# Earlier weight prefetch around the branch and output projections, low-part weight splits moved to the Pool engine for the middle section, and re-timed waits and norm steps in the feed-forward tail

A Trainium2 kernel in raw Bass, reviewed for correctness before it was run.

## The reference

~~~python
import math
import jax, jax.numpy as jnp
from jax import lax
import numpy as np
D_MODEL = 1024
BATCH = 1
SEQ = 1024
DEPTH = 1
CONV_WIDTH = D_MODEL // 2
CONV_K = 3
N_HEADS = 4
HEAD_DIM = D_MODEL // 16
V_DIM = 2 * HEAD_DIM
ATTN_WIDTH = N_HEADS * V_DIM
N_BRANCH = 2
D_FF = 4 * D_MODEL
Q_BLOCK = 128
EPS = 1e-6
IN_WIDTH = 3 * CONV_WIDTH + 3 * ATTN_WIDTH + N_BRANCH * D_MODEL
kernel_name = "hybrid_shortconv_diffattn_alibi_encoder"
def rmsnorm(x, g):
    xf = x.astype(jnp.float32)
    y = xf * lax.rsqrt(jnp.mean(xf * xf, axis=-1, keepdims=True) + EPS)
    return (y * g.astype(jnp.float32)).astype(x.dtype)
def alibi_slopes():
    i = jnp.arange(1, N_HEADS + 1, dtype=jnp.float32)
    return jnp.exp2(-8.0 * i / N_HEADS)
def diff_attention(q1, q2, k1, k2, v, lam):
    b, h, s, _ = q1.shape
    nb = s // Q_BLOCK
    scale = HEAD_DIM ** -0.5
    slopes = alibi_slopes()
    kpos = jnp.arange(s, dtype=jnp.float32)
    def to_blocks(q):
        return q.reshape(b, h, nb, Q_BLOCK, HEAD_DIM).transpose(2, 0, 1, 3, 4)
    starts = jnp.arange(nb, dtype=jnp.int32) * Q_BLOCK
    def block(args):
        q1b, q2b, start = args
        qpos = (start + jnp.arange(Q_BLOCK, dtype=jnp.int32)).astype(jnp.float32)
        bias = -slopes[:, None, None] * jnp.abs(qpos[:, None] - kpos[None, :])
        s1 = jnp.einsum('bhqd,bhkd->bhqk', q1b, k1).astype(jnp.float32) * scale + bias
        s2 = jnp.einsum('bhqd,bhkd->bhqk', q2b, k2).astype(jnp.float32) * scale + bias
        a = jax.nn.softmax(s1, axis=-1) - lam * jax.nn.softmax(s2, axis=-1)
        return jnp.einsum('bhqk,bhkv->bhqv', a.astype(v.dtype), v)
    o = lax.map(block, (to_blocks(q1), to_blocks(q2), starts))
    return o.transpose(1, 2, 0, 3, 4).reshape(b, h, s, V_DIM)
def mixing_block(u, w_in, b_gate, conv_w, w_conv_out, lambda_qk, subln_g,
                 w_attn_out, w_o, lam_init):
    b, s, _ = u.shape
    proj = u @ w_in
    cw, aw = CONV_WIDTH, ATTN_WIDTH
    offs = [cw, 2 * cw, 3 * cw, 3 * cw + aw, 3 * cw + 2 * aw, 3 * cw + 3 * aw]
    hc, bc, cc, q, k, v, gates = jnp.split(proj, offs, axis=-1)
    inner = cc * hc
    pad = jnp.pad(inner, ((0, 0), (CONV_K // 2, CONV_K // 2), (0, 0)))
    conv = pad[:, 0:s] * conv_w[0]
    for tap in range(1, CONV_K):
        conv = conv + pad[:, tap:tap + s] * conv_w[tap]
    y_conv = (bc * conv) @ w_conv_out
    q = q.reshape(b, s, N_HEADS, 2, HEAD_DIM)
    k = k.reshape(b, s, N_HEADS, 2, HEAD_DIM)
    q1 = q[:, :, :, 0].transpose(0, 2, 1, 3)
    q2 = q[:, :, :, 1].transpose(0, 2, 1, 3)
    k1 = k[:, :, :, 0].transpose(0, 2, 1, 3)
    k2 = k[:, :, :, 1].transpose(0, 2, 1, 3)
    vh = v.reshape(b, s, N_HEADS, V_DIM).transpose(0, 2, 1, 3)
    lq = lambda_qk.astype(jnp.float32)
    lam = (jnp.exp(jnp.sum(lq[0] * lq[1])) - jnp.exp(jnp.sum(lq[2] * lq[3]))
           + lam_init)
    o = diff_attention(q1, q2, k1, k2, vh, lam)
    o = rmsnorm(o, subln_g) * (1.0 - lam_init)
    o = o.transpose(0, 2, 1, 3).reshape(b, s, ATTN_WIDTH)
    y_attn = o @ w_attn_out
    g = jax.nn.sigmoid((gates + b_gate.reshape(-1)).astype(jnp.float32))
    g = g.reshape(b, s, N_BRANCH, D_MODEL)
    merged = (g[:, :, 0] * y_conv + g[:, :, 1] * y_attn).astype(u.dtype)
    return merged @ w_o
def setup_inputs(seed: int = 0) -> dict:
    key = jax.random.key(seed)
    ks = jax.random.split(key, 12)
    f32 = jnp.float32
    n = lambda k, shp: jax.random.normal(k, shp, dtype=f32)
    return {
        "x": n(ks[0], (BATCH, SEQ, D_MODEL)),
        "w_in": n(ks[1], (DEPTH, D_MODEL, IN_WIDTH)) * D_MODEL ** -0.5,
        "b_gate": 0.01 * n(ks[2], (DEPTH, N_BRANCH, D_MODEL)),
        "conv_w": n(ks[3], (DEPTH, CONV_K, CONV_WIDTH)) * CONV_K ** -0.5,
        "w_conv_out": n(ks[4], (DEPTH, CONV_WIDTH, D_MODEL)) * CONV_WIDTH ** -0.5,
        "lambda_qk": 0.1 * n(ks[5], (DEPTH, 4, HEAD_DIM)),
        "subln_g": 1.0 + 0.02 * n(ks[6], (DEPTH, V_DIM)),
        "w_attn_out": n(ks[7], (DEPTH, ATTN_WIDTH, D_MODEL)) * ATTN_WIDTH ** -0.5,
        "w_o": n(ks[8], (DEPTH, D_MODEL, D_MODEL)) * D_MODEL ** -0.5,
        "norm_g": 1.0 + 0.02 * n(ks[9], (DEPTH, 4, D_MODEL)),
        "w_ff1": n(ks[10], (DEPTH, D_MODEL, D_FF)) * D_MODEL ** -0.5,
        "w_ff2": n(ks[11], (DEPTH, D_FF, D_MODEL)) * D_FF ** -0.5,
    }
def reference(x, w_in, b_gate, conv_w, w_conv_out, lambda_qk, subln_g,
              w_attn_out, w_o, norm_g, w_ff1, w_ff2):
    h = x
    for l in range(DEPTH):
        lam_init = 0.8 - 0.6 * math.exp(-0.3 * l)
        u = rmsnorm(h, norm_g[l, 0])
        m = mixing_block(u, w_in[l], b_gate[l], conv_w[l], w_conv_out[l],
                         lambda_qk[l], subln_g[l], w_attn_out[l], w_o[l], lam_init)
        h = h + rmsnorm(m, norm_g[l, 1])
        u = rmsnorm(h, norm_g[l, 2])
        f = jnp.square(jax.nn.relu(u @ w_ff1[l])) @ w_ff2[l]
        h = h + rmsnorm(f, norm_g[l, 3])
    return h
_drawn_inputs = setup_inputs
def setup_inputs(seed=0):
    import zlib
    import numpy as np
    out = dict(_drawn_inputs(seed))
    spreads = {}
    factors = {'b_gate': 8.0, 'subln_g': 5.575}
    for name, (base, spread) in spreads.items():
        noise = np.random.default_rng([zlib.crc32(name.encode()), seed]).standard_normal(out[name].shape)
        drawn = base * np.exp(spread * noise) if base else spread * noise
        out[name] = __import__('jax').numpy.asarray(drawn.astype(out[name].dtype))
    for name, factor in factors.items():
        out[name] = (out[name] * factor).astype(out[name].dtype)
    return out
~~~

## The kernel before

This version passed the check below.

Parts that the change does not touch are left out, as marked.

~~~python
from contextlib import ExitStack
import concourse.bass as bass
from concourse import mybir
ALU = mybir.AluOpType
ACT = mybir.ActivationFunctionType
F32 = mybir.dt.float32
F32R = mybir.dt.float32r
P = 128
D = 1024
S = 1024
KT = D // P
TT = S // P
HALF = 512
NH = S // HALF
CONV_K = 3
CT = D // 2 // P
HEADS = 4
HD = D // 16
QB = S // P
FF = 4 * D
FFC = 4
CHUNKS = FF // P // FFC
EPS = 1e-6
LAM_INIT = 0.8 - 0.6
SCALE = HD ** -0.5
SLOPES = [2.0 ** (-8.0 * (h + 1) / HEADS) for h in range(HEADS)]
RING = 2
PAR_G = 0
PAR_B = PAR_G + 4 * KT
PAR_C = PAR_B + 2 * KT
PAR_S = PAR_C + CONV_K * CT
NPAR = PAR_S + 1
COL_H, COL_B, COL_C = 0, CT * P, 2 * CT * P
COL_Q = 3 * CT * P
COL_K = COL_Q + HEADS * P
COL_V = COL_K + HEADS * P
COL_G = COL_V + HEADS * P
def steps(text):
    return [(word[:-1], int(word[-1])) for word in text.split()]
TURN = steps("C7 q0 O0 q1 T7 TL7 k0 AV1 k1 v0 O1 v1 S0 h0 VT0 X0 M0 C0 h1 S1 X1 T0 M1 TL0 C1 c0 S2 X2 T1 M2 "
             "TL1 C2 c1 S3 X3 b0 T2 M3 TL2 C3 b1 S4 X4 g0 T3 M4 TL3 C4 g1 AV0 S5 X5 T4 M5 TL4 C5 g2 S6 X6 T5 "
             "M6 TL5 C6 g3 S7 X7 T6 M7 TL6")
FROM_LAST_HEAD = steps("C7 O0 T7 TL7 AV1 O1")
FIRST_TURN = [x for x in TURN if x not in FROM_LAST_HEAD]
AFTER = [steps("C7 g0 O0 g1 T7 TL7 ZS0 g2 AV1 ZS1 g3 O1 ZS2"), steps("ZS3 OS0 g0 OS1 g1 OS2 g2 OS3 g3")]
PANELS = ["q", "k", "v", "h", "c", "b", "g"]
GATE_PANELS = 2
HEAD_PANELS = len(PANELS) - 1 + GATE_PANELS
HEAD_UNITS = 2 * HEAD_PANELS
GATE_TURNS = 2 * KT // GATE_PANELS
TB = {x: n for n, x in enumerate([x for x in FIRST_TURN if x[0] in ("VT", "T", "AV", "O")]
                                 + [x for x in FROM_LAST_HEAD if x[0] in ("T", "AV", "O")])}
TB_USES = len(TB)
def laced(units, side):
    return [x for n, unit in enumerate(units) for x in [unit] + side.get(n, [])]
def half_chunk(c, h):
    return [("F1", c, h, j) for j in range(FFC)] + [("F2", c, h, k) for k in range(KT)]
def mid_norms(h, first_u, per_unit):
    side = {n: [] for n in range(first_u + KT // per_unit)}
    side[0] = [("MS", h)]
    for n in range(KT // 2 + 1):
        if n > 0:
            side[n + 1] += [("Q", h, 2 * n - 2), ("Q", h, 2 * n - 1)]
        side[n + 1] += [("R", h, 2 * n), ("R", h, 2 * n + 1)] if n < KT // 2 else [("HS", h)]
    for n in range(KT):
        side[first_u + n // per_unit].append(("U", h, n))
    return side
MIDDLE = (laced([("W", n) for n in range(KT)], mid_norms(0, KT - 2, 4))
          + laced(half_chunk(0, 0), mid_norms(1, 2 * KT - 8, 2)) + half_chunk(0, 1))
TILES_HALF = TT // NH
LAST = CHUNKS - 1
_side = {n: [("YQ", 0, 2 * n), ("YQ", 0, 2 * n + 1)] for n in range(KT // 2)}
_side[4] = [("YN", 0)] + [("Y", 0, k) for k in range(KT // 2)]
_side[5] = [("Y", 0, k) for k in range(KT // 2, KT)]
for _k in range(KT):
    _side.setdefault(min(5 + _k, 11), []).insert(0 if _k < KT - 1 else 1, ("YQ", 1, _k))
for _t in range(TILES_HALF):
    _side[(6, 8, 10, 11)[_t]].append(("YT", 0, _t))
END = half_chunk(LAST, 0) + laced(half_chunk(LAST, 1), _side) + [("YN", 1)] + [("Y", 1, k) for k in range(KT)]
FF_BANKS = (0, 1, 6, 7)
RES_BANKS = (2, 3, 5)
SUM_BANK = 4
PASSES = ((0, 0), (0, 1), (1, 0))
def unit_of(i, kind, n, after=False):
    if after:
        return i * (2 * GATE_PANELS) + (2 * HEADS * (len(PANELS) - 1) + n)
    return i * HEAD_UNITS + (2 * PANELS.index(kind) + n)
def panel_of(i, kind, n, after=False, ahead=0):
# ... lines 89 to 95 left out
def build(nc, x, w_in, b_gate, conv_w, w_conv_out, lambda_qk, subln_g, w_attn_out, w_o, norm_g,
          w_ff1, w_ff2, out):
    ctx = ExitStack()
    def sb(name, shape, dt=F32, scope=None):
        return (scope or ctx).enter_context(nc.sbuf_tensor(name, shape, dt))
    def sem(name):
        return ctx.enter_context(nc.semaphore(name))
    with ctx:
# ... lines 104 to 157 left out
        psum = ctx.enter_context(nc.psum_tensor("psum", [P, 8, HALF], F32))
        SB, TBK = 2, 6
        gates = nc.dram_tensor("gates_scratch", [2, KT, P, S], F32, kind="Internal").ap()
# ... lines 161 to 245 left out
        P_BR = HEADS * (len(PANELS) - 1) + 2 * KT
        P_WO = P_BR + KT
        P_FF = P_WO + NH * KT
        FF_PANELS = FFC + KT // 2
        P_LOOP = P_FF + (NH - 1) * FF_PANELS
        P_END = P_LOOP + (LAST + NH) * FF_PANELS
        GATE_UNITS = 2 * GATE_PANELS
        FF1_UNITS, FF2_UNITS = NH * FFC, NH * KT
        FF_UNITS = FF1_UNITS + FF2_UNITS
        BANKS = len(FF_BANKS)
# ... lines 256 to 259 left out
        def wait(eng, semaphore, value):
            if not isinstance(value, int) or value > 0:
                eng.wait_ge(semaphore, value)
        def ff_panel(c, h, kind, n):
            return (P_FF if c == 0 else P_LOOP + LAST * FF_PANELS) + h * FF_PANELS + (n if kind == "F1" else FFC + n // 2)
        block = ctx.enter_context(nc.Block())
        @block.sync
        def _(sp):
            def load(panel, slot, *pairs):
                wait(sp, w_split, panel - (RING - 1))
                for dst, src in pairs:
                    sp.dma_start(dst, src).then_inc(w_landed[slot], 32 // len(pairs))
            def w_in_panel(panel, slot, column):
                load(panel, slot, (w_raw[slot][:], w_in_t.rearrange("p k (b c) -> p k b c", c=P)
                                   [:, :, bass.ds(column, 1)].rearrange("p k b c -> p k (b c)")))
# ... lines 275 to 279 left out
            for h in range(NH):
                for t in range(h * TT // NH, (h + 1) * TT // NH):
                    sp.dma_start(xn[:, t], x_tiles[:, t]).then_inc(x_landed[t], 16)
                head_panels(0, [h])
            head_panels(0, range(NH, HEAD_PANELS))
            with sp.Fori(1, HEADS) as i:
                head_panels(i, range(HEAD_PANELS))
            with sp.Fori(HEADS, GATE_TURNS) as i:
                for g in range(GATE_PANELS):
                    w_in_panel(i * GATE_PANELS + (P_BR - 2 * KT + g), g % RING, i * GATE_PANELS + (COL_G // P + g))
            def branch_panels(i):
                for j in range(RING):
                    cols = bass.ds(i * (RING * P) + j * P, P)
                    load(i * RING + (P_BR + j), j, (w_raw[j][:, 0:CT], w_co_t[:, :, cols]),
                         (w_raw[j][:, CT:KT], w_ao_t[:, :, cols]))
                    for h in range(NH):
                        if isinstance(i, int):
                            sp.wait_ge(gate_stored[h], 16 * (KT + i * RING + j + 1))
                        sp.wait_ge(br_read, i * (4 * RING) + 4 * j + 2 * h + 2)
                        sp.dma_start(gate_in[h][:], gates[:, bass.ds(i * RING + j, 1), :, half_cols[h]]
                                     .rearrange("b o p c -> p (b o) c")).then_inc(gate_landed[h], 16)
            branch_panels(0)
            for h in range(NH):
                sp.wait_ge(gate_stored[h], 16 * 2 * KT)
            with sp.Fori(1, KT // RING) as i:
                branch_panels(i)
            for h in range(NH):
                with sp.Fori(0, KT // RING) as i:
                    for j in range(RING):
                        load(i * RING + (P_WO + h * KT + j), j,
                             (w_raw[j][:], w_o_t[:, :, bass.ds(i * (RING * P) + j * P, P)]))
                        if h == 0:
                            sp.wait_ge(br_done, 4 * KT)
                            sp.dma_start(x2[:, bass.ds(i * RING + j, 1)], x_tiles[:, bass.ds(i * RING + j, 1)]
                                         ).then_inc(x2_landed, 16)
            def ff_panels(c, first):
                for j in range(FFC):
                    load(first + j, j % RING, (w_raw[j % RING][:], w1_t[:, :, bass.ds(c * (FFC * P) + j * P, P)]))
                for j in range(KT // 2):
                    slot = (FFC + j) % RING
                    load(first + (FFC + j), slot,
                         (w_raw[slot][:].rearrange("p (k d) c -> p k (d c)", d=2),
                          w2_t[:, bass.ds(c * FFC, FFC), j * 2 * P:(j + 1) * 2 * P]))
            for h in range(NH):
# ... lines 324 to 328 left out
            for b in range(2):
                for t in range(TILES_HALF):
                    if b == 0:
                        sp.wait_ge(ost1_act, t + 1)
                    else:
                        sp.wait_ge((ost1_act, ost1_vec)[t % 2], (TILES_HALF, 0)[t % 2] + t // 2 + 1)
                    sp.dma_start(out_tiles[:, TILES_HALF + t, half_cols[b]], ost1[t][:, half_cols[b]]
                                 ).then_inc(stored1, 16)
            sp.wait_ge(stored0, 16 * TILES_HALF)
            sp.wait_ge(stored1, 16 * 2 * TILES_HALF)
        @block.gpsimd
        def _(pool):
            nc.gpsimd.memset(ident[:], 1.0).then_inc(setup, 1)
            pool.wait_ge(setup, 1)
            nc.gpsimd.affine_select(out=ident[:], in_=ident[:], compare_op=ALU.is_equal, fill=0.0, base=0,
                                    pattern=[[-1, P]], channel_multiplier=1).then_inc(setup, 1)
            nc.gpsimd.memset(ones[:], 1.0).then_inc(setup, 1)
            nc.gpsimd.iota(table[:], [[-1, 2 * S - P]], base=S - P, channel_multiplier=1,
                           allow_small_or_imprecise_dtypes=True).then_inc(setup, 1)
            nc.gpsimd.memset(inner[:], 0.0).then_inc(setup, 1)
            pool.wait_ge(wo_done, 1)
            for h in range(NH):
                nc.gpsimd.memset(ssq[h][:], 0.0).then_inc(msq_added, 1)
            pool.wait_ge(msq_added, NH)
            for h in range(NH):
                with pool.Fori(0, KT // RING) as i:
                    for j in range(RING):
                        pool.wait_ge(msq_ready, i * RING + (h * KT + j + 1))
                        pool.wait_ge(msq_added, i * RING + (h * KT + j + 2))
                        nc.gpsimd.tensor_tensor(ssq[h][:], ssq[h][:], relu[j][:], ALU.add).then_inc(msq_added, 1)
            for t in range(TILES_HALF):
                pool.wait_ge(ost0_ready, 2 * (t + 1))
                nc.gpsimd.dma_start(out_tiles[:, t], ost0[:]).then_inc(stored0, 16)
        @block.tensor
        def _(pe):
            pe.sem_inc(m_ready, 2)
            def product(bank, stat, moving, kts):
                terms = [(kt, a, b) for kt in kts for a, b in PASSES]
                for t, (kt, a, b) in enumerate(terms):
                    mm = nc.tensor.matmul(bank, stat(a, kt), moving(b, kt), start=(t == 0),
                                          stop=(t == len(terms) - 1))
                return mm
            pe.wait_ge(par_landed, 16 * 5)
            pe.wait_ge(setup, 3)
            nc.tensor.transpose(psum[:, 7, 0:NPAR], par_rows[:], ident[0:NPAR, 0:NPAR]).then_inc(par_t, 1)
            def turn_x(h):
                pe.wait_ge(xn_ready, (h + 1) * (TT // NH))
                for kt in range(KT):
                    n = h * KT + kt
# ... lines 378 to 382 left out
            def walk(i, steps, after=False):
                for kind, n in steps:
                    if kind in PANELS:
                        h = n % NH
                        panel, slot, _ = panel_of(i, kind, n, after)
                        if h == 0:
                            pe.wait_ge(w_split, panel + 1)
                        if kind == "q":
                            wait(pe, gate_ready, i * GATE_UNITS - (1 - h))
# ... lines 392 to 405 left out
                        product(psum[:, h], lambda a, kt: w_hl[slot][a][:, kt],
                                lambda b, kt: act_hl[b][:, kt, half_cols[h]], range(KT)).then_inc(proj_done, 1)
                    elif kind == "S":
                        if n == 0:
# ... lines 410 to 420 left out
                    elif kind in ("VT", "T"):
                        if kind == "VT":
                            pe.wait_ge(vt_ready, i * 2 + 2)
                        else:
                            pe.wait_ge(a_ready, i * QB + (n + 1 if n < 7 else 0))
                        wait(pe, tb_free, tb_use(i, kind, n))
                        src = vt if kind == "VT" else e[0]
# ... lines 428 to 454 left out
            pe.wait_ge(gate_ready, GATE_TURNS * GATE_UNITS)
            pe.wait_ge(zlo_ready, CT)
            pe.wait_ge(olo_ready, HEADS)
            with pe.Fori(0, KT // RING) as i:
                for j in range(RING):
                    pe.wait_ge(w_split, i * RING + (P_BR + j + 1))
                    for h in range(NH):
                        for br in range(2):
                            pe.wait_ge(br_read, i * (4 * RING) + (4 * j + 2 * h + br + 1))
                            src = (z_hl, o_hl)[br]
                            product(psum[:, 2 * h + br], lambda a, kt: w_hl[j][a][:, CT * br + kt],
                                    lambda b, kt: src[b][:, kt, half_cols[h]], range(CT)).then_inc(br_done, 1)
            pe.wait_ge(br_read, 4 * KT + 4)
            pe.wait_ge(merged_ready, NH * KT)
            def w_o_unit(slot, panel, number, h):
                pe.wait_ge(w_split, panel + 1)
                pe.wait_ge(m_ready, number + 1)
                product(psum[:, slot], lambda a, kt: w_hl[slot][a][:, kt],
                        lambda b, kt: act_hl[b][:, kt, half_cols[h]], range(KT)).then_inc(wo_done, 1)
            with pe.Fori(0, KT // RING) as i:
                for j in range(RING):
                    w_o_unit(j, i * RING + (P_WO + j), i * RING + j, 0)
            def ff1_unit(bank, slot, h):
                product(psum[:, bank], lambda a, kt: w_hl[slot][a][:, kt],
                        lambda b, kt: act_hl[b][:, kt, half_cols[h]], range(KT)).then_inc(ff_done, 1)
            def ff2_unit(bank, slot, dd, h):
                product(psum[:, bank], lambda a, kt: w_hl[slot][a][:, 2 * kt + dd],
                        lambda b, kt: f_hl[b][:, kt, half_cols[h]], range(FFC)).then_inc(ff_done, 1)
            def square_sum(n):
                pe.wait_ge(sq_ready, n + 1)
                nc.tensor.matmul(psum[:, SUM_BANK], ones[:], sq[n % 2][:], start=(n % KT == 0),
                                 stop=(n % KT == KT - 1)).then_inc(sq_summed, 1)
            def walk2(items):
                for kind, *where in items:
                    if kind == "W":
                        n, = where
                        w_o_unit(n % RING, P_WO + KT + n, KT + n, 1)
                    elif kind == "MS":
                        h, = where
                        pe.wait_ge(msq_added, NH + KT * (h + 1))
                        wait(pe, dev_ready, 2 * h)
                        nc.tensor.matmul(psum[:, SUM_BANK], ones[:], ssq[h][:], start=True, stop=True
                                         ).then_inc(msum_done, 1)
                    elif kind == "R":
                        h, kt = where
                        n = h * KT + kt
                        if n == 0:
                            pe.wait_ge(x2_landed, 16 * TT)
                        wait(pe, h_sum_ready, n - 2)
                        for t in range(4):
# ... lines 505 to 512 left out
                    elif kind == "F1":
                        c, h, j = where
                        panel = ff_panel(c, h, "F1", j)
                        pe.wait_ge(w_split, panel + 1)
                        if c + h == 0:
                            if j < NH:
                                pe.wait_ge(m_ready, 2 + NH * KT - 1 + j)
                        else:
                            pe.wait_ge(acc_done, c * FF2_UNITS + h * KT - BANKS + j + 1)
                        if c == 0 and j == 0:
                            pe.wait_ge(u2_ready, (h + 1) * KT)
                        ff1_unit(FF_BANKS[j % BANKS], panel % RING, h)
                    elif kind == "F2":
                        c, h, k = where
                        panel = ff_panel(c, h, "F2", k)
                        if k % 2 == 0:
                            pe.wait_ge(w_split, panel + 1)
                        if k == 0:
                            pe.wait_ge(f_ready, c * FF1_UNITS + (h + 1) * FFC)
                        if k < BANKS:
                            pe.wait_ge(relu_done, c * FF1_UNITS + h * FFC + k + 1)
                        else:
                            pe.wait_ge(acc_done, c * FF2_UNITS + h * KT + k - BANKS + 1)
                        ff2_unit(FF_BANKS[k % BANKS], panel % RING, k % 2, h)
                    elif kind == "YQ":
                        h, kt = where
                        if kt == 0:
                            pe.wait_ge(dev_ready, 2 * NH + h)
                        square_sum((NH + h) * KT + kt)
                    elif kind == "YT":
                        _, t = where
                        pe.wait_ge(y_ready, KT)
                        wait(pe, ost0_ready, 2 * t)
# ... lines 546 to 549 left out
                    elif kind == "Y" and where[0] == 1:
                        _, kt = where
                        if kt == 0:
                            pe.wait_ge(acc_done, CHUNKS * FF2_UNITS)
                            pe.wait_ge(ost0_ready, 2 * TILES_HALF)
                            pe.wait_ge(dev_ready, 3 * NH)
                        pe.wait_ge(y_ready, KT + kt + 1)
# ... lines 557 to 561 left out
            with pe.Fori(1, LAST) as i:
                for j in range(FFC):
                    pe.wait_ge(w_split, i * FF_PANELS + (P_LOOP + j + 1))
                    for h in range(NH):
                        u = NH * j + h
                        if u < BANKS:
                            pe.wait_ge(acc_done, i * FF2_UNITS - BANKS + u + 1)
                        else:
                            pe.wait_ge(relu_done, i * FF1_UNITS + (u - BANKS + 1))
                        ff1_unit(FF_BANKS[u % BANKS], j % RING, h)
                for j in range(KT // 2):
                    pe.wait_ge(w_split, i * FF_PANELS + (P_LOOP + FFC + j + 1))
                    for dd in range(2):
                        for h in range(NH):
                            u = 4 * j + 2 * dd + h
                            if u < NH:
                                pe.wait_ge(f_ready, i * FF1_UNITS + (FF1_UNITS - 1 + h))
                            if u < BANKS:
                                pe.wait_ge(relu_done, i * FF1_UNITS + (FF1_UNITS - BANKS + u + 1))
                            else:
                                pe.wait_ge(acc_done, i * FF2_UNITS + (u - BANKS + 1))
                            ff2_unit(FF_BANKS[u % BANKS], (FFC + j) % RING, dd, h)
            walk2(END)
        @block.scalar
        def _(act):
# ... lines 587 to 589 left out
            act.dma_start(lqk[:].rearrange("p n c -> p (n c)"),
                          lambda_qk.rearrange("l n c -> l (n c)").to_broadcast([P, 4 * HD])).then_inc(par_landed, 16)
            def split_hi(panel, slot, turns):
                act.wait_ge(w_landed[slot], turns * 32 + 32)
                nc.scalar.activation(w_hl[slot][0][:], w_raw[slot][:], ACT.Copy).then_inc(w_hi, 1)
# ... lines 595 to 620 left out
            def walk(i, steps, after=False):
                for kind, n in steps:
                    if kind in PANELS:
# ... lines 624 to 641 left out
                        elif kind == "g":
# ... lines 643 to 648 left out
                            act.dma_start(one(gates.rearrange("b k p s -> p (b k) s"), i * GATE_PANELS + n // 2)
                                          [:, half_cols[h]], staging[h][:]).then_inc(gate_stored[h], 16)
                        if h == 1:
                            split_hi(*panel_of(i, kind, n, after, RING))
# ... lines 653 to 661 left out
                    elif kind == "AV":
                        wait(act, o_scaled, i * 2 - n)
                        act.wait_ge(tb_done, tb_use(i, kind, n) + 1)
                        nc.scalar.activation(dev[:], psum[:, TBK], ACT.Square).then_inc(osq_ready, 1)
                    elif kind == "O":
                        act.wait_ge(tb_done, tb_use(i, kind, n) + 1)
# ... lines 668 to 686 left out
            with act.Fori(0, KT // RING) as i:
                for j in range(RING):
                    act.wait_ge(br_done, i * (4 * RING) + (4 * j + 4))
                    split_hi(i * RING + (P_BR + j + RING), j, i + (P_BR + j + RING) // RING)
            def w_o_square(slot, number):
                act.wait_ge(wo_done, number + 1)
                act.wait_ge(msq_added, number + 1)
                nc.scalar.activation(relu[slot][:], psum[:, slot], ACT.Square).then_inc(msq_ready, 1)
            def split_next(panel):
                if panel + RING < P_END:
                    split_hi(panel + RING, panel % RING, panel // RING + 1)
            with act.Fori(0, KT // RING) as i:
                for j in range(RING):
                    w_o_square(j, i * RING + j)
                    split_hi(i * RING + (P_WO + j + RING), j, i + (P_WO + j + RING) // RING)
            def relu_squared_unit(bank, unit, hidden, slot, next_split=None):
                act.wait_ge(ff_done, unit + 1)
                wait(act, f_ready, hidden - 1)
                nc.scalar.activation(relu[slot][:], psum[:, bank], ACT.Relu).then_inc(relu_done, 1)
                if next_split:
                    next_split()
                act.wait_ge(relu_done, hidden + 1)
                nc.scalar.activation(relu[slot][:], relu[slot][:], ACT.Square).then_inc(relu_squared, 1)
            def deviation(n):
                wait(act, rstd_ready, n)
                nc.scalar.activation(dev[:], psum[:, SUM_BANK], ACT.Sqrt, bias=eps, scale=1.0 / D
                                     ).then_inc(dev_ready, 1)
            def walk2(items):
                for kind, *where in items:
                    if kind == "W":
                        n, = where
                        w_o_square(n % RING, KT + n)
# ... lines 719 to 736 left out
                    elif kind == "F1":
                        c, h, j = where
                        if c + h + j == 0:
                            act.wait_ge(msq_added, NH + NH * KT)
                        relu_squared_unit(FF_BANKS[j % BANKS], c * FF_UNITS + h * (FFC + KT) + j,
                                          c * FF1_UNITS + h * FFC + j, j % 2,
                                          lambda: split_next(ff_panel(c, h, "F1", j)))
                    elif kind == "F2":
                        c, h, k = where
                        if k % 2 == 1:
                            act.wait_ge(ff_done, c * FF_UNITS + h * (FFC + KT) + FFC + k + 1)
                            split_next(ff_panel(c, h, "F2", k))
                    elif kind == "YQ":
                        h, kt = where
                        act.wait_ge(acc_done, LAST * FF2_UNITS + h * KT + kt + 1)
                        squares((NH + h) * KT + kt, acc[:, h, kt])
                    elif kind == "YN":
                        h, = where
                        act.wait_ge(sq_summed, (NH + h + 1) * KT)
                        deviation(2 * NH + h)
                    elif kind == "YT":
                        _, t = where
# ... lines 759 to 762 left out
            with act.Fori(1, LAST) as i:
                for j in range(FF_PANELS):
# ... lines 765 to 771 left out
                    else:
                        act.wait_ge(ff_done, i * FF_UNITS + (FF1_UNITS + 4 * (j - FFC) + 4))
                        split_hi(*nxt)
            walk2(END)
# ... lines 776 to 782 left out
        def _(dve):
            vec = nc.vector
            def lo_part(dst_hl, idx, src, semaphore, gain=None):
                hi, lo = dst_hl[0][idx].bitcast(F32), dst_hl[1][idx]
                if gain is None:
                    return vec.tensor_tensor(lo, src, hi, ALU.subtract).then_inc(semaphore, 1)
                return vec.scalar_tensor_tensor(out=lo, in0=src, scalar=gain, in1=hi, op0=ALU.mult,
                                                op1=ALU.subtract).then_inc(semaphore, 1)
            def split_lo(panel, slot):
                dve.wait_ge(w_hi, panel + 1)
                vec.tensor_tensor(w_hl[slot][1][:], w_raw[slot][:], w_hl[slot][0][:].bitcast(F32), ALU.subtract
                                  ).then_inc(w_split, 1)
            vec.memset(eps, EPS).then_inc(vec_setup, 1)
            dve.wait_ge(par_landed, 16 * 5)
# ... lines 797 to 942 left out
            with dve.Fori(0, KT // RING) as i:
                for j in range(RING):
                    for h in range(NH):
                        n = NH * j + h
                        for br in range(2):
                            if br == 0:
                                dve.wait_ge(gate_landed[h], i * (16 * RING) + 16 * (j + 1))
                            dve.wait_ge(br_done, i * (4 * RING) + (2 * n + br + 1))
                            vec.scalar_tensor_tensor(out=prod[br][:], in0=gate_in[h][:, br], scalar=1.0,
                                                     in1=psum[:, 2 * h + br], op0=ALU.add, op1=ALU.mult
                                                     ).then_inc(br_read, 1)
                            if br == 1 and h == 1:
                                split_lo(i * RING + (P_BR + j + RING), j)
                        dve.wait_ge(br_read, i * (4 * RING) + (4 + 2 * n + 2))
                        vec.tensor_tensor(prod[2][:], prod[0][:], prod[1][:], ALU.add).then_inc(merge_steps, 1)
                        hi = one(act_hl[0], i * RING + j)[:, half_cols[h]]
                        lo = one(act_hl[1], i * RING + j)[:, half_cols[h]]
                        dve.wait_ge(merge_steps, i * (4 * RING) + (2 * n + 1))
                        vec.tensor_scalar(hi, prod[2][:], 0.5, None, ALU.mult).then_inc(merge_steps, 1)
                        dve.wait_ge(merge_steps, i * (4 * RING) + (2 * n + 2))
                        vec.scalar_tensor_tensor(out=lo, in0=prod[2][:], scalar=0.5, in1=hi.bitcast(F32),
                                                 op0=ALU.mult, op1=ALU.subtract).then_inc(merged_ready, 1)
            def w_o_copy(slot, number, kt, h):
                dve.wait_ge(msq_ready, number + 1)
                vec.tensor_scalar(one(m, kt)[:, half_cols[h]], psum[:, slot], 1.0, None, ALU.mult
                                  ).then_inc(m_ready, 1)
            def split_next(panel):
                if panel + RING < P_END:
                    split_lo(panel + RING, panel % RING)
# ... lines 972 to 979 left out
            def scale_by(out_ap, in_ap, norm, kt, semaphore):
                col = PAR_G + norm * KT + kt
                vec.scalar_tensor_tensor(out=out_ap, in0=in_ap, scalar=par[:, col:col + 1], in1=rstd[:],
                                         op0=ALU.mult, op1=ALU.mult).then_inc(semaphore, 1)
            def split_f(slot, hidden, j, h):
                dve.wait_ge(relu_squared, hidden + 1)
                vec.tensor_copy(f_hl[0][:, j, half_cols[h]], relu[slot][:]).then_inc(fhi_ready, 1)
                dve.wait_ge(fhi_ready, hidden + 1)
                lo_part(f_hl, (slice(None), j, half_cols[h]), relu[slot][:], f_ready)
            def walk2(items):
                for kind, *where in items:
                    if kind == "W":
                        n, = where
                        w_o_copy(n % RING, KT + n, n, 1)
                        split_next(P_WO + KT + n)
                    elif kind == "MS":
                        h, = where
                        inverse(2 * h)
                    elif kind == "R":
                        h, kt = where
                        n = h * KT + kt
                        span = m[:, kt, half_cols[h]]
                        if kt == 0:
                            dve.wait_ge(m_ready, 2 + (h + 1) * KT)
                        scale_by(span, span, 1, kt, m_scaled)
                        dve.wait_ge(m_scaled, n + 1)
                        dve.wait_ge(res_done, n + 1)
                        vec.tensor_tensor(span, psum[:, RES_BANKS[n % 3]], span, ALU.add).then_inc(h_sum_ready, 1)
                    elif kind == "HS":
                        h, = where
# ... lines 1010 to 1015 left out
                            for s in range(2):
                                dve.wait_ge(gate_stored[s], 16 * 2 * KT)
                        wait(dve, u2_ready, n - 1)
                        scale_by(staging[n % 2][:], m[:, kt, half_cols[h]], 2, kt, u2_scaled)
                        for k in ([kt - 1] if kt > 0 else []) + ([kt] if kt == KT - 1 else []):
                            dve.wait_ge(u2_hi, h * KT + k + 1)
                            lo_part(act_hl, (slice(None), k, half_cols[h]), staging[k % 2][:], u2_ready)
                    elif kind == "F1":
                        c, h, j = where
                        split_next(ff_panel(c, h, "F1", j))
                        split_f(j % 2, c * FF1_UNITS + h * FFC + j, j, h)
                    elif kind == "F2":
                        c, h, k = where
                        dve.wait_ge(ff_done, c * FF_UNITS + h * (FFC + KT) + FFC + k + 1)
                        bank = psum[:, FF_BANKS[k % BANKS]]
                        if c == 0:
                            vec.tensor_copy(acc[:, h, k], bank).then_inc(acc_done, 1)
                        else:
                            dve.wait_ge(acc_done, c * FF2_UNITS)
                            vec.tensor_tensor(acc[:, h, k], bank, acc[:, h, k], ALU.add).then_inc(acc_done, 1)
                        if k % 2 == 1:
                            split_next(ff_panel(c, h, "F2", k))
                    elif kind == "YN":
                        h, = where
                        inverse(2 * NH + h)
                        dve.wait_ge(acc_done, LAST * FF2_UNITS + (h + 1) * KT)
                    elif kind == "Y":
                        h, kt = where
                        scale_by(acc[:, h, kt], acc[:, h, kt], 3, kt, y_scaled)
                        dve.wait_ge(y_scaled, h * KT + kt + 1)
                        span = m[:, kt, half_cols[h]]
                        vec.tensor_tensor(span, span, acc[:, h, kt], ALU.add).then_inc(y_ready, 1)
                    elif kind == "YT":
                        _, t = where
                        dve.wait_ge(yt_done[0], t + 1)
                        wait(dve, stored0, 16 * t)
                        vec.tensor_copy(ost0[:, HALF:D], psum[:, 3]).then_inc(ost0_ready, 1)
            walk2(MIDDLE)
            with dve.Fori(1, LAST) as i:
                for j in range(FF_PANELS):
                    nxt = (i * FF_PANELS + (P_LOOP + j + RING), j % RING)
                    if j < FFC:
                        for h in range(NH):
                            split_f(h, i * FF1_UNITS + (NH * j + h), j, h)
                            if h == 1:
                                split_lo(*nxt)
                    else:
                        for dd in range(2):
                            for h in range(NH):
                                u = 4 * (j - FFC) + 2 * dd + h
                                dve.wait_ge(ff_done, i * FF_UNITS + (FF1_UNITS + u + 1))
                                dve.wait_ge(acc_done, i * FF2_UNITS)
                                span = acc[:, h, 2 * (j - FFC) + dd]
# ... lines 1069 to 1076 left out
NAMES = ["x", "w_in", "b_gate", "conv_w", "w_conv_out", "lambda_qk", "subln_g", "w_attn_out", "w_o", "norm_g",
         "w_ff1", "w_ff2"]
def kernel(**inputs):
# ... lines 1080 to 1084 left out
    for name in NAMES:
        a = np.ascontiguousarray(inputs[name])
        arrays[f"in_{name}"] = a
        args.append(nc.dram_tensor(f"in_{name}", a.shape, mybir.dt.from_np(a.dtype), kind="ExternalInput").ap())
    args.append(nc.dram_tensor("out_0", (1, S, D), F32, kind="ExternalOutput").ap())
# ... lines 1090 to 1093 left out
~~~

## The change

The change aims to shorten engine stalls between the branch merge, the output projection and the feed-forward chunks. SP loads branch panels 42 to 47 and `w_o` panels 48 and 49 one turn earlier. Pool takes over the low-part split of panels 58 to 81, so the Vector engine is free for norms and evacuation. The tensor engine starts the first output-projection half and each half-chunk's first `F2` product on narrower waits, and the closing norm separates squaring (`YS`) from summing (`YQ`).

~~~diff
--- before.py
+++ after.py
@@ -54,8 +54,10 @@
 def laced(units, side):
     return [x for n, unit in enumerate(units) for x in [unit] + side.get(n, [])]
 def half_chunk(c, h):
     return [("F1", c, h, j) for j in range(FFC)] + [("F2", c, h, k) for k in range(KT)]
+def panel_ends(items):
+    return [x for x in items if x[0] in ("W", "F1") or x[0] == "F2" and x[3] % 2 == 1]
 def mid_norms(h, first_u, per_unit):
     side = {n: [] for n in range(first_u + KT // per_unit)}
     side[0] = [("MS", h)]
     for n in range(KT // 2 + 1):
@@ -68,16 +70,22 @@
 MIDDLE = (laced([("W", n) for n in range(KT)], mid_norms(0, KT - 2, 4))
           + laced(half_chunk(0, 0), mid_norms(1, 2 * KT - 8, 2)) + half_chunk(0, 1))
 TILES_HALF = TT // NH
 LAST = CHUNKS - 1
-_side = {n: [("YQ", 0, 2 * n), ("YQ", 0, 2 * n + 1)] for n in range(KT // 2)}
-_side[4] = [("YN", 0)] + [("Y", 0, k) for k in range(KT // 2)]
-_side[5] = [("Y", 0, k) for k in range(KT // 2, KT)]
-for _k in range(KT):
-    _side.setdefault(min(5 + _k, 11), []).insert(0 if _k < KT - 1 else 1, ("YQ", 1, _k))
-for _t in range(TILES_HALF):
-    _side[(6, 8, 10, 11)[_t]].append(("YT", 0, _t))
-END = half_chunk(LAST, 0) + laced(half_chunk(LAST, 1), _side) + [("YN", 1)] + [("Y", 1, k) for k in range(KT)]
+def end_norms():
+    side = {n: [] for n in range(FFC + KT)}
+    for n in range(KT // 2 + 1):
+        side[n] += [("YQ", 0, k) for k in (2 * n - 2, 2 * n - 1) if n > 0]
+        side[n] += [("YS", 0, k) for k in (2 * n, 2 * n + 1) if n < KT // 2]
+    side[4] += [("YN", 0)]
+    for k in range(KT):
+        side[5 + k // 4].append(("Y", 0, k))
+        side[FFC + k] += ([("YQ", 1, k - 1)] if k > 0 else []) + [("YS", 1, k)]
+    for t in range(TILES_HALF):
+        side[(7, 8, 10, 11)[t]].append(("YT", 0, t))
+    return side
+END = (half_chunk(LAST, 0) + laced(half_chunk(LAST, 1), end_norms()) + [("YQ", 1, KT - 1), ("YN", 1)]
+       + [("Y", 1, k) for k in range(KT)])
 FF_BANKS = (0, 1, 6, 7)
 RES_BANKS = (2, 3, 5)
 SUM_BANK = 4
 PASSES = ((0, 0), (0, 1), (1, 0))
@@ -286,33 +294,41 @@
                 head_panels(i, range(HEAD_PANELS))
             with sp.Fori(HEADS, GATE_TURNS) as i:
                 for g in range(GATE_PANELS):
                     w_in_panel(i * GATE_PANELS + (P_BR - 2 * KT + g), g % RING, i * GATE_PANELS + (COL_G // P + g))
-            def branch_panels(i):
+            def branch_load(i, j, panel):
+                cols = bass.ds(i * (RING * P) + j * P, P)
+                load(panel, j, (w_raw[j][:, 0:CT], w_co_t[:, :, cols]), (w_raw[j][:, CT:KT], w_ao_t[:, :, cols]))
+            def w_o_load(i, j, panel):
+                load(panel, j, (w_raw[j][:], w_o_t[:, :, bass.ds(i * (RING * P) + j * P, P)]))
+            def branch_turn(i, next_load):
                 for j in range(RING):
-                    cols = bass.ds(i * (RING * P) + j * P, P)
-                    load(i * RING + (P_BR + j), j, (w_raw[j][:, 0:CT], w_co_t[:, :, cols]),
-                         (w_raw[j][:, CT:KT], w_ao_t[:, :, cols]))
+                    next_load(j)
                     for h in range(NH):
                         if isinstance(i, int):
                             sp.wait_ge(gate_stored[h], 16 * (KT + i * RING + j + 1))
                         sp.wait_ge(br_read, i * (4 * RING) + 4 * j + 2 * h + 2)
                         sp.dma_start(gate_in[h][:], gates[:, bass.ds(i * RING + j, 1), :, half_cols[h]]
                                      .rearrange("b o p c -> p (b o) c")).then_inc(gate_landed[h], 16)
-            branch_panels(0)
+            for j in range(RING):
+                branch_load(0, j, P_BR + j)
+            branch_turn(0, lambda j: branch_load(1, j, P_BR + RING + j))
             for h in range(NH):
                 sp.wait_ge(gate_stored[h], 16 * 2 * KT)
+            with sp.Fori(1, KT // RING - 1) as i:
+                branch_turn(i, lambda j: branch_load(i + 1, j, i * RING + (P_BR + RING + j)))
+            branch_turn(KT // RING - 1, lambda j: w_o_load(0, j, P_WO + j))
+            sp.wait_ge(br_done, 4 * KT)
+            for j in range(RING):
+                sp.dma_start(x2[:, j], x_tiles[:, j]).then_inc(x2_landed, 16)
             with sp.Fori(1, KT // RING) as i:
-                branch_panels(i)
-            for h in range(NH):
-                with sp.Fori(0, KT // RING) as i:
-                    for j in range(RING):
-                        load(i * RING + (P_WO + h * KT + j), j,
-                             (w_raw[j][:], w_o_t[:, :, bass.ds(i * (RING * P) + j * P, P)]))
-                        if h == 0:
-                            sp.wait_ge(br_done, 4 * KT)
-                            sp.dma_start(x2[:, bass.ds(i * RING + j, 1)], x_tiles[:, bass.ds(i * RING + j, 1)]
-                                         ).then_inc(x2_landed, 16)
+                for j in range(RING):
+                    w_o_load(i, j, i * RING + (P_WO + j))
+                    sp.dma_start(x2[:, bass.ds(i * RING + j, 1)], x_tiles[:, bass.ds(i * RING + j, 1)]
+                                 ).then_inc(x2_landed, 16)
+            with sp.Fori(0, KT // RING) as i:
+                for j in range(RING):
+                    w_o_load(i, j, i * RING + (P_WO + KT + j))
             def ff_panels(c, first):
                 for j in range(FFC):
                     load(first + j, j % RING, (w_raw[j % RING][:], w1_t[:, :, bass.ds(c * (FFC * P) + j * P, P)]))
                 for j in range(KT // 2):
@@ -349,23 +365,34 @@
             pool.wait_ge(wo_done, 1)
             for h in range(NH):
                 nc.gpsimd.memset(ssq[h][:], 0.0).then_inc(msq_added, 1)
             pool.wait_ge(msq_added, NH)
-            for h in range(NH):
-                with pool.Fori(0, KT // RING) as i:
-                    for j in range(RING):
-                        pool.wait_ge(msq_ready, i * RING + (h * KT + j + 1))
-                        pool.wait_ge(msq_added, i * RING + (h * KT + j + 2))
-                        nc.gpsimd.tensor_tensor(ssq[h][:], ssq[h][:], relu[j][:], ALU.add).then_inc(msq_added, 1)
+            def add_squares(number, slot, h):
+                pool.wait_ge(msq_ready, number + 1)
+                pool.wait_ge(msq_added, number + 2)
+                nc.gpsimd.tensor_tensor(ssq[h][:], ssq[h][:], relu[slot][:], ALU.add).then_inc(msq_added, 1)
+            with pool.Fori(0, KT // RING) as i:
+                for j in range(RING):
+                    add_squares(i * RING + j, j, 0)
+            pool.wait_ge(w_split, P_WO + KT + RING)
+            for panel, item in enumerate(panel_ends(MIDDLE), P_WO + KT):
+                slot, nxt = panel % RING, panel + RING
+                pool.wait_ge(w_hi, nxt + 1)
+                nc.gpsimd.tensor_tensor(w_hl[slot][1][:], w_raw[slot][:], w_hl[slot][0][:].bitcast(F32), ALU.subtract
+                                        ).then_inc(w_split, 1)
+                if item[0] == "W":
+                    add_squares(KT + item[1], item[1] % RING, 1)
             for t in range(TILES_HALF):
                 pool.wait_ge(ost0_ready, 2 * (t + 1))
                 nc.gpsimd.dma_start(out_tiles[:, t], ost0[:]).then_inc(stored0, 16)
         @block.tensor
         def _(pe):
             pe.sem_inc(m_ready, 2)
-            def product(bank, stat, moving, kts):
+            def product(bank, stat, moving, kts, last=None):
                 terms = [(kt, a, b) for kt in kts for a, b in PASSES]
                 for t, (kt, a, b) in enumerate(terms):
+                    if last and t == len(terms) - len(PASSES):
+                        pe.wait_ge(*last)
                     mm = nc.tensor.matmul(bank, stat(a, kt), moving(b, kt), start=(t == 0),
                                           stop=(t == len(terms) - 1))
                 return mm
             pe.wait_ge(par_landed, 16 * 5)
@@ -463,10 +490,10 @@
                             pe.wait_ge(br_read, i * (4 * RING) + (4 * j + 2 * h + br + 1))
                             src = (z_hl, o_hl)[br]
                             product(psum[:, 2 * h + br], lambda a, kt: w_hl[j][a][:, CT * br + kt],
                                     lambda b, kt: src[b][:, kt, half_cols[h]], range(CT)).then_inc(br_done, 1)
-            pe.wait_ge(br_read, 4 * KT + 4)
-            pe.wait_ge(merged_ready, NH * KT)
+            pe.wait_ge(br_read, 4 * KT + 2)
+            pe.wait_ge(merged_ready, NH * KT - 1)
             def w_o_unit(slot, panel, number, h):
                 pe.wait_ge(w_split, panel + 1)
                 pe.wait_ge(m_ready, number + 1)
                 product(psum[:, slot], lambda a, kt: w_hl[slot][a][:, kt],
@@ -476,19 +503,21 @@
                     w_o_unit(j, i * RING + (P_WO + j), i * RING + j, 0)
             def ff1_unit(bank, slot, h):
                 product(psum[:, bank], lambda a, kt: w_hl[slot][a][:, kt],
                         lambda b, kt: act_hl[b][:, kt, half_cols[h]], range(KT)).then_inc(ff_done, 1)
-            def ff2_unit(bank, slot, dd, h):
+            def ff2_unit(bank, slot, dd, h, last=None):
                 product(psum[:, bank], lambda a, kt: w_hl[slot][a][:, 2 * kt + dd],
-                        lambda b, kt: f_hl[b][:, kt, half_cols[h]], range(FFC)).then_inc(ff_done, 1)
+                        lambda b, kt: f_hl[b][:, kt, half_cols[h]], range(FFC), last).then_inc(ff_done, 1)
             def square_sum(n):
                 pe.wait_ge(sq_ready, n + 1)
                 nc.tensor.matmul(psum[:, SUM_BANK], ones[:], sq[n % 2][:], start=(n % KT == 0),
                                  stop=(n % KT == KT - 1)).then_inc(sq_summed, 1)
             def walk2(items):
                 for kind, *where in items:
                     if kind == "W":
                         n, = where
+                        if n == 0:
+                            pe.wait_ge(merged_ready, NH * KT)
                         w_o_unit(n % RING, P_WO + KT + n, KT + n, 1)
                     elif kind == "MS":
                         h, = where
                         pe.wait_ge(msq_added, NH + KT * (h + 1))
@@ -526,15 +555,17 @@
                         c, h, k = where
                         panel = ff_panel(c, h, "F2", k)
                         if k % 2 == 0:
                             pe.wait_ge(w_split, panel + 1)
+                        last = None
                         if k == 0:
-                            pe.wait_ge(f_ready, c * FF1_UNITS + (h + 1) * FFC)
+                            pe.wait_ge(f_ready, c * FF1_UNITS + (h + 1) * FFC - 1)
+                            last = (f_ready, c * FF1_UNITS + (h + 1) * FFC)
                         if k < BANKS:
                             pe.wait_ge(relu_done, c * FF1_UNITS + h * FFC + k + 1)
                         else:
                             pe.wait_ge(acc_done, c * FF2_UNITS + h * KT + k - BANKS + 1)
-                        ff2_unit(FF_BANKS[k % BANKS], panel % RING, k % 2, h)
+                        ff2_unit(FF_BANKS[k % BANKS], panel % RING, k % 2, h, last)
                     elif kind == "YQ":
                         h, kt = where
                         if kt == 0:
                             pe.wait_ge(dev_ready, 2 * NH + h)
@@ -702,12 +733,12 @@
             def relu_squared_unit(bank, unit, hidden, slot, next_split=None):
                 act.wait_ge(ff_done, unit + 1)
                 wait(act, f_ready, hidden - 1)
                 nc.scalar.activation(relu[slot][:], psum[:, bank], ACT.Relu).then_inc(relu_done, 1)
+                act.wait_ge(relu_done, hidden + 1)
+                nc.scalar.activation(relu[slot][:], relu[slot][:], ACT.Square).then_inc(relu_squared, 1)
                 if next_split:
                     next_split()
-                act.wait_ge(relu_done, hidden + 1)
-                nc.scalar.activation(relu[slot][:], relu[slot][:], ACT.Square).then_inc(relu_squared, 1)
             def deviation(n):
                 wait(act, rstd_ready, n)
                 nc.scalar.activation(dev[:], psum[:, SUM_BANK], ACT.Sqrt, bias=eps, scale=1.0 / D
                                      ).then_inc(dev_ready, 1)
@@ -745,9 +776,9 @@
                         c, h, k = where
                         if k % 2 == 1:
                             act.wait_ge(ff_done, c * FF_UNITS + h * (FFC + KT) + FFC + k + 1)
                             split_next(ff_panel(c, h, "F2", k))
-                    elif kind == "YQ":
+                    elif kind == "YS":
                         h, kt = where
                         act.wait_ge(acc_done, LAST * FF2_UNITS + h * KT + kt + 1)
                         squares((NH + h) * KT + kt, acc[:, h, kt])
                     elif kind == "YN":
@@ -990,9 +1021,8 @@
                 for kind, *where in items:
                     if kind == "W":
                         n, = where
                         w_o_copy(n % RING, KT + n, n, 1)
-                        split_next(P_WO + KT + n)
                     elif kind == "MS":
                         h, = where
                         inverse(2 * h)
                     elif kind == "R":
@@ -1021,10 +1051,11 @@
                             dve.wait_ge(u2_hi, h * KT + k + 1)
                             lo_part(act_hl, (slice(None), k, half_cols[h]), staging[k % 2][:], u2_ready)
                     elif kind == "F1":
                         c, h, j = where
-                        split_next(ff_panel(c, h, "F1", j))
                         split_f(j % 2, c * FF1_UNITS + h * FFC + j, j, h)
+                        if c > 0:
+                            split_next(ff_panel(c, h, "F1", j))
                     elif kind == "F2":
                         c, h, k = where
                         dve.wait_ge(ff_done, c * FF_UNITS + h * (FFC + KT) + FFC + k + 1)
                         bank = psum[:, FF_BANKS[k % BANKS]]
@@ -1032,9 +1063,9 @@
                             vec.tensor_copy(acc[:, h, k], bank).then_inc(acc_done, 1)
                         else:
                             dve.wait_ge(acc_done, c * FF2_UNITS)
                             vec.tensor_tensor(acc[:, h, k], bank, acc[:, h, k], ALU.add).then_inc(acc_done, 1)
-                        if k % 2 == 1:
+                        if k % 2 == 1 and c > 0:
                             split_next(ff_panel(c, h, "F2", k))
                     elif kind == "YN":
                         h, = where
                         inverse(2 * NH + h)
@@ -1050,8 +1081,9 @@
                         dve.wait_ge(yt_done[0], t + 1)
                         wait(dve, stored0, 16 * t)
                         vec.tensor_copy(ost0[:, HALF:D], psum[:, 3]).then_inc(ost0_ready, 1)
             walk2(MIDDLE)
+            dve.wait_ge(w_split, FF_PANELS + P_LOOP + RING)
             with dve.Fori(1, LAST) as i:
                 for j in range(FF_PANELS):
                     nxt = (i * FF_PANELS + (P_LOOP + j + RING), j % RING)
                     if j < FFC:
~~~

## The check

The check is the build for the chip, then a run in the instruction-level simulator with its race detector on. The run must end, and the outputs must be finite and agree with the reference within bounds. The ways it can end:

A. it passes
B. a data race: two accesses to the same memory (SBUF, PSUM or DRAM) that nothing orders, a PSUM bank conflict among them
C. a semaphore race: a wait that different increments can meet, or an increment or clear that is not ordered with a wait and can change what the wait sees
D. deadlock or hang: instructions wait on each other for ever, whether the build finds the cycle, the simulator stops, or the run times out
E. NaN or inf turns up in an output or on the way
F. wrong values: finite, but they differ from the reference by more than the check allows
G. a read of memory that was never written or still holds another tile's data, or an access out of bounds
H. the build refuses the kernel: no space, an operand or instruction that the hardware rules do not allow, or a check of the builder such as low-precision accumulation
I. the chip stops the program with an error

## The review, before the run

Constants: KT=8, RING=2, P_BR=40, P_WO=48, P_FF=64, P_LOOP=72, FF_PANELS=8, P_END=144.

**Split hand-over, `w_split`.** Vector splits panels 0..57; its first `w_o` loop should end at P_WO+7+2=57, giving 58. Pool waits `P_WO + KT + RING` = 58. `panel_ends(MIDDLE)` has 8 W, 8 F1 and 8 odd F2 items, so panels 56..79 produce splits 58..81 and the count reaches 82. Vector waits `FF_PANELS + P_LOOP + RING` = 82 and its loop resumes at panel 82. In F1 and F2, `c > 0` removes exactly the MIDDLE splits. The two incrementing engines never overlap.

**Pool's buffers.**
- Pool reads `w_raw` and the high part after `pool.wait_ge(w_hi, nxt + 1)`.
- ACT issues that high split only after `wo_done` or `ff_done` for the slot's previous panel, so PE has finished with the low part that Pool overwrites.
- SP reloads `w_raw` only after `w_split >= panel - 1`, which also orders Pool's successive writes to one slot.
- The operands match the old Vector call. Pool producing the matmul low operand (probably float32r) is a small build risk. No operand is in PSUM.

**Pool deadlock.** The add for W n follows the split of 58+n, whose high part ACT makes right after `w_o_square(n)`. ACT's square for number KT+n needs only adds up to KT+n-2. MS 0 needs `msq_added` 10, supplied by the first Fori. MS 1 needs 18, complete after W7. No cycle.

**SP prefetch.** The order is 40, 41; turn 0 loads 42, 43; trips 1 and 2 load 44..47; turn 3 loads 48, 49; then 50..55 and 56..63. Load 42 waits `w_split` 41, met in the gate walk. Load 44 waits 43, met while Vector handles kt=0, whose gate is already issued. Turn 3 waits for `gate_stored` of at most 256. The `br_done` 32 wait follows the last gate load, so it cannot block it. `x2_landed` still totals 128.

**Early output projection.** `br_read` 34 is base 4 + 28 + 2, so banks 0 and 1 have been read at kt=7. `merged_ready` 15 covers every h=0 column, because h=0 precedes h=1. Vector may still read banks 2 and 3 and write h=1 columns, which are disjoint. W0 waits for 16 before banks 2 and 3 or h=1 columns are used.

This is the place that deserves least trust. `wo_done >= 1` used to mean that all merging was over. It now releases Pool's `ssq` memset and ACT's write of `relu[0]` while Vector may still use `prod` and `gate_in[1]`. The allocation lines are not shown and `sb` takes a `scope`. If those buffers share bytes, this is an unordered access. Nothing visible shows such sharing.

**F2 k=0.** PE waits `f_ready` at one less than full, then at full before terms 9..11, the kt=3 passes. kt 0..2 are complete at the first wait. PE writes bank 0 after its own `relu_done`, while ACT may read bank 7.

**ACT and Vector order in F1.** Square before split, and `split_f` before `split_next`, only move work ahead of a wait that does not depend on it. `relu` reuse keeps its `f_ready` wait.

**END.**
- Each YS precedes its YQ by one side slot. YS(0,0) and YS(0,1) fill the two `sq` buffers, and YS(0,2) needs a sum done in side 1.
- YQ(0,7) and YN 0 are in side 4. YQ(1,0) in side 5 waits `dev_ready` 5 before reusing bank 4.
- YS(1,k) follows F2(7,1,k), whose `acc_done` comes before any later Vector wait.
- Y(0,*) sits in sides 5 and 6, and YT starts at 7 with `y_ready` 8. The final YQ(1,7) precedes YN 1.
- The visible `walk2` branches ignore a kind they do not handle.

**Numerics and initialisation.** The same subtractions and products run in the same order per result, and no new read precedes its write.

Chances: A 66%, B 15%, C 3%, D 5%, E 1%, F 3%, G 1%, H 5%, I 1%.

Forecast: A.

## The result

The version passed the check.

## Which parts matter

Each of these was run through the same check:

- the change without its part at lines 290 to 358 (from `def branch_panels(i):`) of the kernel before: deadlocked ("DeadlockException: Deadlock detected! / simulate(): machine quiescent with 7 timeline(s) still parked — deadlock: /   core 0 I-2583: parked on SemWait { wait: SyncWait { sync_type: semaphore, id: 126, ant_name: Some("w_split"), wait_mode: sem_ge_imm, wait_value: Some(59), wait_reg: None }, receive_overhead_ns: 12 }")
- the change without its part at lines 706 to 994 (from `if next_split:`) of the kernel before: failed with a data race ("RaceCondition: Single-core race (core 0) / WRITE(w_lo0) without proper synchronization with prior op WRITE(w_lo0) which is DVE instruction #716, but this WRITE is only synchronized with DVE instructions through #714. / Prior Instruction I-6544 : DVE TensorTensor wait:S[w_hi_ready]>=59 out=[dt.float32r@w_lo0_set:[[1024, 128], [1, 1024]]] in=[dt.float32@w_raw0_set:[[1024, 128], [1, 1024]], dt.float32@w_hi0_set:[[1024, 128], [1, 1024]]] op=AluOpType.subtract  update:S[w_split]++1")

## Why

The version passed the check, so each account below explains a clean run. Two partial runs bear on the transfer of the low-part split, though each also reverts other parts. The other places rest on the code and the clean run.

**Split hand-over.** Vector's last split before `walk2(MIDDLE)` is panel 57, so `w_split` reaches 58. Pool starts behind `pool.wait_ge(w_split, P_WO + KT + RING)`, which is 58. `panel_ends(MIDDLE)` yields 8 W, 8 F1 and 8 odd F2 items. Panels 56 to 79 therefore trigger splits 58 to 81, and the count becomes 82. Vector resumes behind `dve.wait_ge(w_split, FF_PANELS + P_LOOP + RING)`, which is 82.

**Without the part at lines 290 to 358.** That range holds the SP reordering and Pool's split loop. The run deadlocked with a timeline parked on `w_split` at 59. Vector's middle walk no longer splits, and its next split lies after `walk2(MIDDLE)` and after the wait for 82. So nothing supplies the 59th increment.

Two visible waits need that value: PE's W 2 (panel 58) and SP's load of panel 60. The message names no engine, but its `sem_ge_imm` with `wait_reg: None` fits PE's W 2, whose value is a constant; SP's is computed from its loop value. The SP reordering was reverted in the same run, so that run says nothing about it alone.

**Without the part at lines 706 to 994.** Vector's `split_next(P_WO + KT + n)` returns in the W branch. For n=0 it is panel 58, slot 0, waiting `w_hi` at 59. Pool's first item is also panel 58, slot 0, waiting 59. The detector reported two unordered writes of `w_lo0`, the earlier a Vector subtract waiting for 59. That the other write is Pool's is inferred. Adding a second splitter without removing the first breaks the kernel. The same part holds the ACT order and the `YS` rename, on which this run gives no evidence.

**Reuse of a slot.** Pool waits `pool.wait_ge(w_hi, nxt + 1)`. In F1 and F2, ACT makes that high part only after `ff_done` for the product that last read the slot. ACT's lines after `w_o_square` in W are left out. SP overwrites `w_raw` only after `wait(sp, w_split, panel - (RING - 1))`, which means panel-2 is split.

**SP prefetch.** Loads 44 and 45 need splits 42 and 43. Vector makes these at kt 0 and 1, whose gate loads SP already issued in turn 0. The same distance holds through loads 48 and 49. Loading one turn further ahead would put the wait before the gate load that feeds it. Not run.

**Early output projection.** `br_read` starts at 4, so 34 is 4 + 28 + 2: banks 0 and 1 are read out at kt=7. `merged_ready` 15 lacks only kt=7, h=1, and the first half reads `half_cols[0]`. Banks 2 and 3 and the other columns wait for 16 at W 0. Vector waits for `br_read` 34 before the steps that bring `merged_ready` to 15, so the second wait implies the first. A `merged_ready` wait of 14 would let PE read the kt=7 columns of the first half while Vector may still have to write them. Not run.

**F2 k=0.** Twelve terms, with `last` taken before term 9, the first kt=3 term. kt 0 to 2 are covered by the earlier wait.

**Closing norm.** Each `YS` stands before its `YQ`. At most two squares are outstanding, matching `sq[n % 2]`. Bank 4 is reused only after `dev_ready` 5.

**Not settled by the evidence.** The allocation lines are left out, so the placement of `ssq`, `relu`, `prod` and `gate_in` is unknown. The clean detector run found no conflict after the early `wo_done`. No run isolates the early waits or the `YS`/`YQ` split.

## On a chip

The pass leaves the speed open: the Trainium skill's SBUF page says a VectorE instruction with two SBUF inputs contends with a GpSimd instruction that reads SBUF, so the moved splits may block Vector or be blocked by it. Whether the Pool engine rounds its subtraction into the float32r low part exactly as Vector does on silicon rests on nothing shown.

## The review in hindsight

The forecast was right. The deciding step was the count of the split hand-over, 58 to 82, together with the remark that "`c > 0` removes exactly the MIDDLE splits". Both partial runs bear on that place: one stalls at 59, the other reports unordered writes of `w_lo0`, the earlier being Vector's split of panel 58.

The SP distances, the `br_read` value of 34 and the `last` wait at term 9 were worked with numbers and agree with the clean run. The review gave B 15% for possible sharing of bytes by `prod`, `gate_in` and the buffers released by the early `wo_done`. The printed lines could not close that; the detector run reported no conflict. The float32r doubt is answered for the build: the kernel was accepted with Pool writing the same operand that the tool message shows as `dt.float32r`.

## What to carry to other kernels

When work moves from one engine to another, check that the old engine stops exactly where the new one starts: the runs here show a missing producer as a wait that is never met and a doubled producer as unordered writes. Compute the counter's value at both ends of the hand-over and make each engine wait for it before its first increment. When a wait is narrowed, count out whether the smaller count, together with the other waits in front of the next instruction, still covers every bank and column that it touches.
